# A change to a kernel

A Trainium2 kernel in raw Bass. Each change is traced through the code before it is run; then its result is given, and at the end why.

## The inputs

From the reference program:

~~~python
D_MODEL = 2048
BATCH = 1
SEQ = 256
DEPTH = 1
GRID_W = 64
CTX_LEN = 256
EPS = 1e-6
MLA_HEADS = 8
MLA_NOPE = 128
MLA_ROPE = 64
MLA_V = 128
MLA_Q_RANK = 512
MLA_KV_RANK = 512
MLA_SCALE = (MLA_NOPE + MLA_ROPE) ** -0.5
ROPE_BASE = 10000.0
NA_HEADS = 4
NA_HEAD_DIM = 128
NA_KH = 8
NA_KW = 16
NA_SCALE = NA_HEAD_DIM ** -0.5
FN_GROUPS = 4
FN_CH = 128
MLA_WIDTH = MLA_HEADS * MLA_V
NA_WIDTH = NA_HEADS * NA_HEAD_DIM
FN_WIDTH = FN_GROUPS * FN_CH
MIX_WIDTH = MLA_WIDTH + NA_WIDTH + FN_WIDTH
IN_SPLITS = (MLA_Q_RANK, MLA_KV_RANK, MLA_ROPE, NA_WIDTH, NA_WIDTH, NA_WIDTH, FN_WIDTH)
IN_COLS = sum(IN_SPLITS)
D_FF = 5632
CONV_W = 3
Q_BLOCK = 128
HEAD_DIM = 64
A_Q_HEADS = 16
A_KV_HEADS = 4
A_GROUP = A_Q_HEADS // A_KV_HEADS
WINDOW = 128
B_HEADS = 16
BLOCK = 128
D_FF_2 = ((8 * D_MODEL // 3 + 255) // 256) * 256
A_Q_W = A_Q_HEADS * HEAD_DIM
A_KV_W = A_KV_HEADS * HEAD_DIM
B_W = B_HEADS * HEAD_DIM
IN_WIDTH = sum(IN_SPLITS_2)
_drawn_inputs = setup_inputs
def setup_inputs(seed=0):
    out = dict(first_inputs(seed))
    for name, value in second_inputs(seed + 1).items():
        if name != "x":
            out[name + "_2"] = value
    return out
def setup_inputs(seed=0):
    import zlib
    import numpy as np
    out = dict(_drawn_inputs(seed))
    spreads = {}
    factors = {'g_attn': 7.577,
     'g_ffn': 3.292,
     'g_q': 8.0,
     'g_kv': 8.0,
     'na_rpb': 8.0,
     'conv_b': 4.058,
     'norm_mix_g_2': 5.144,
     'sink_logits_2': 17.777,
     'norm_ffn_g_2': 4.065,
     'norm_final_g_2': 7.653}
    for name, (base, spread) in spreads.items():
        noise = np.random.default_rng([zlib.crc32(name.encode()), seed]).standard_normal(out[name].shape)
        drawn = base * np.exp(spread * noise) if base else spread * noise
        out[name] = __import__('jax').numpy.asarray(drawn.astype(out[name].dtype))
    for name, factor in factors.items():
        out[name] = (out[name] * factor).astype(out[name].dtype)
    return out
~~~

## The kernel

This version passes the check below. Parts that the changes do not touch are left out, as marked.

~~~python
from contextlib import ExitStack
import numpy as np
import concourse.bass as bass
from concourse import mybir
F32 = mybir.dt.float32
F32R = mybir.dt.float32r
ALU = mybir.AluOpType
ACT = mybir.ActivationFunctionType
AX_X = mybir.AxisListType.X
P = 128
D = 2048
T = 256
KT = D // P
FF = 5632
FT = FF // P
R = 4
RR = 6
LEAD = R
LAG = 2
CH = 1024
GW = 512
CPG = KT // 2
EPS = 1e-6
BIG = 1e30
MLA_H, NOPE, ROPE, VD, RANK = 8, 128, 64, 128, 512
RT = RANK // P
MLA_SCALE = (NOPE + ROPE) ** -0.5
NA_H, NA_ROWS, GRID_W, NA_KH, NA_KW = 4, 4, 64, 8, 16
NA_SCALE = 128 ** -0.5
FN_G = 4
HEADS = MLA_H + NA_H
A_H, A_KV, B_H, HD = 16, 4, 16, 64
PAIRS = A_H // 2
# ... lines 34 to 38 left out
for _name, _n in (("b_first", 4 * KT), ("b_late", 4 * KT), ("g_attn", KT), ("g_ffn", KT),
                  ("g_q", RT), ("g_kv", RT), ("conv_w", 3 * 2 * FT), ("conv_b", 2 * FT),
                  ("g_final", KT), ("g_mix2", KT), ("g_ffn2", KT), ("g_final2", KT),
                  ("sink", 2 * A_H), ("eps", 1)):
# ... lines 43 to 53 left out
for _s, _n in (("kn", CPG), ("vn", CPG), ("uqn", 4), ("uqr", 2), ("ukn", 4), ("ukv", 4), ("f", CPG), ("qn", CPG),
               ("out", 4 * CPG), ("up", 22 * CPG), ("down", 2 * FT),
               ("qa", 2 * CPG), ("kva", CPG), ("qkb", 4 * CPG), ("vb", 2 * CPG), ("gates", 8 * CPG),
               ("bra", 16), ("brb", 16), ("out2", 4 * CPG), ("up2", 22 * CPG), ("down2", 2 * FT)):
# ... lines 58 to 60 left out
BASE = {s: AT[(s, 0)] for s in dict.fromkeys(q[0] for q in CHUNKS)}
# ... lines 62 to 65 left out
for _s, _per in (("kn", 2), ("vn", 2), ("ukn", 2), ("ukv", 2), ("qn", 2), ("f", 2)):
# ... lines 67 to 85 left out
FIRST_EXTRA = {}
_n = 0
for _c in range(N_CHUNKS):
    FIRST_EXTRA[_c] = _n
# ... lines 90 to 97 stand in the diff
for _s, _n in (("out", 8), ("up", 88), ("down", 16), ("qa", 8), ("kva", 2), ("qkb", 16),
               ("bra", 16), ("brb", 16), ("out2", 16), ("up2", 88), ("down2", 16)):
    SUMS[_s] = N_SUMS
    N_SUMS += _n
O2_AT = {7: (0, 1), 8: (2,), 9: (3, 4, 5, 6, 7)}
ROWS = {}
N_ROWS = 0
for _s, _n in (("kva", 2), ("vb", 4)):
    ROWS[_s] = N_ROWS
    N_ROWS += _n
NORM = {}
_t = 0
for _i, (_s, _n) in enumerate((("ffn", KT), ("fin", KT), ("mix2", KT), ("ffn2", KT), ("fin2", KT))):
# ... lines 111 to 119 left out
    for half, where in enumerate((pos // GRID_W, pos % GRID_W)):
# ... lines 121 to 152 left out
def two_blocks(nc, stream, cvec_d, c_bc_d, vecs_d, xc_d, x_d, rpb, w_fnet, base_tab, rope_tab, dft_tab, na_mask,
               stick_tab, dist_tab, outT):
    ctx = ExitStack()
    with ctx:
        def sem(name):
            return ctx.enter_context(nc.semaphore(name))
# ... lines 159 to 168 left out
        hi, _ = place("hi", [P, R, CH], F32R)
        lo, _ = place("lo", [P, R, CH], F32R)
        x, home = place("x", [P, KT, T])
        tmp, tmp_at = place("tmp", [P, 4, T])
        base, _ = place("base", [P, 2 * P + 2])
        ident, ones, pick = base[:, 0:P], base[:, P:2 * P], base[0:4, 2 * P:2 * P + 2]
# ... lines 175 to 191 left out
        pair, both_at = place("pair", [P, KT, 2, T], F32R)
        reg = top[0]
        assert reg + 96 * K1 <= nc.sbuf_usable_end, reg + 96 * K1 - nc.sbuf_usable_end
        both, _ = place("both", [P, KT, 2, 2, T], F32R, both_at)
# ... lines 196 to 200 left out
        qn, _ = place("qn", [P, NA_H, T], at=reg + 48 * K1)
# ... lines 202 to 207 left out
        qnope, _ = place("qnope", [P, MLA_H, T], at=home)
# ... lines 209 to 216 left out
        of_raw, _ = place("of_raw", [P, FN_G, T], at=reg + 88 * K1)
        hid, _ = place("hid", [P, FT, 2, T], F32R, reg)
        sq_acc, _ = place("sq_acc", [P, 2, 2, T], at=reg + 88 * K1)
        sq_slot, _ = place("sq_slot", [P, 2, 2, T], at=reg + 92 * K1)
        gate, _ = place("gate", [P, 4, T], at=reg + 88 * K1)
        val, _ = place("val", [P, 4, T], at=reg + 92 * K1)
        qa, _ = place("qa", [P, PAIRS, T], at=reg)
        ka, _ = place("ka", [P, 2, T], at=reg + 8 * K1)
        va, _ = place("va", [P, 2, A_KV * HD], at=reg + 10 * K1)
        qkb, _ = place("qkb", [P, 2 * PAIRS, T], at=reg + 12 * K1)
# ... lines 227 to 237 left out
        ps = ctx.enter_context(nc.psum_tensor("ps", [P, 8, 512], F32))
# ... lines 239 to 241 left out
        def half(bank, i):
            return ps[:, bank, i * T:(i + 1) * T]
# ... lines 244 to 254 left out
        hi_ready, lo_ready, weights_used, extra_used = sem("hi_ready"), sem("lo_ready"), sem("weights_used"), sem("extra_used")
# ... lines 256 to 271 left out
        flipped, flips_copied, mixed = sem("flipped"), sem("flips_copied"), sem("mixed")
        bias_masked = sem("bias_masked")
        fn_copied = sem("fn_copied")
        o_raw, om_hi, om_lo, on_hi, on_lo, of_hi, of_lo = (sem("o_raw"), sem("om_hi"), sem("om_lo"), sem("on_hi"),
                                                           sem("on_lo"), sem("of_hi"), sem("of_lo"))
        uv_done, uv_copied, spec_done, spec_copied, fn_done = (sem("uv_done"), sem("uv_copied"), sem("spec_done"),
                                                              sem("spec_copied"), sem("fn_done"))
        sums_ready, rows_copied, resid = sem("sums_ready"), sem("rows_copied"), sem("resid")
        sq_piece, sq_added, sq_sum, mix_ms, x_between = (sem("sq_piece"), sem("sq_added"), sem("sq_sum"), sem("mix_ms"),
# ... lines 281 to 288 left out
        sw_scores, sw_biased, sw_max, sw_neg = sem("sw_scores"), sem("sw_biased"), sem("sw_max"), sem("sw_neg")
        sw_exps, sw_sum, sw_probs, sw_flip, sw_flipc = (sem("sw_exps"), sem("sw_sum"), sem("sw_probs"),
                                                       sem("sw_flip"), sem("sw_flipc"))
        sb_z, sb_zb, sb_ln, sb_sp, sb_suffix, sb_d, sb_a = (sem("sb_z"), sem("sb_zb"), sem("sb_ln"), sem("sb_sp"),
# ... lines 293 to 298 stand in the diff
        def split_view(part, c, k, n):
            return part[:, c % R, 0:k * n].rearrange("p (k n) -> p k n", k=k)
        def split_hi(e, a, b):
            for c in range(a, min(b, N_CHUNKS)):
                p = POS[("weights", c)]
                e.wait_ge(landed[p % RR], 16 * (p // RR + 1))
                if c >= R:
                    e.wait_ge(weights_used, c - R + 1)
                if CHUNKS[c][0] == "kr":
                    src = raw_of(p)[:, 0:CH // 2].rearrange("p (k n) -> p k n", n=ROPE)
                    dst = hi[:, c % R, :].rearrange("p (k j n) -> p k j n", j=2, n=ROPE)
                    e.activation(dst[:, :, 0], src, ACT.Copy)
                    e.activation(dst[:, :, 1], src, ACT.Copy).then_inc(hi_ready, 1)
                else:
                    e.activation(hi[:, c % R, :], raw_of(p), ACT.Copy).then_inc(hi_ready, 1)
        def split_lo(e, a, b):
            for c in range(a, min(b, N_CHUNKS)):
                p = POS[("weights", c)]
                e.wait_ge(hi_ready, c + 1)
                if CHUNKS[c][0] == "kr":
                    src = raw_of(p)[:, 0:CH // 2].rearrange("p (k n) -> p k n", n=ROPE)
                    dst = lo[:, c % R, :].rearrange("p (k j n) -> p k j n", j=2, n=ROPE)
                    top_ = hi[:, c % R, :].rearrange("p (k j n) -> p k j n", j=2, n=ROPE)
                    e.tensor_tensor(dst[:, :, 0], src, top_[:, :, 0].bitcast(F32), ALU.subtract)
                    e.tensor_tensor(dst[:, :, 1], src, top_[:, :, 1].bitcast(F32), ALU.subtract).then_inc(lo_ready, 1)
                else:
                    e.tensor_tensor(lo[:, c % R, :], raw_of(p), hi[:, c % R, :].bitcast(F32), ALU.subtract)\
                        .then_inc(lo_ready, 1)
                for i in range(FIRST_EXTRA[c], FIRST_EXTRA[c] + EXTRA.get(c, 0)):
                    late_dot(e, i)
# ... lines 329 to 344 left out
        def group(e, c0, n_chunks, kpc, w, jobs, need=None):
            for ch in range(n_chunks):
                c = c0 + ch
                e.wait_ge(lo_ready, c + 1)
                for k in range(kpc):
                    kt = ch * kpc + k
                    if need is not None:
                        need(kt)
                    last = jobs(kt, split_view(hi, c, kpc, w)[:, k], split_view(lo, c, kpc, w)[:, k],
                                kt == 0, kt == n_chunks * kpc - 1)
                last.then_inc(weights_used, 1)
        def features(e, bank, whi, wlo, act, first, last):
            out = ps[:, bank, :]
            both_ = act.rearrange("p s t -> p (s t)")
            if first:
                e.matmul(out, whi, both_, start=True, stop=False)
                return e.matmul(out[:, T:2 * T], wlo, act[:, 0, :], start=False, stop=False)
            e.matmul(out[:, T:2 * T], wlo, act[:, 0, :], start=False, stop=False)
            return e.matmul(out, whi, both_, start=False, stop=last)
        def three(e, out, whi, wlo, ahi, alo, first, last):
            e.matmul(out, whi, ahi, start=first, stop=False, skip_group_check=True)
            e.matmul(out, whi, alo, start=False, stop=False, skip_group_check=True)
            return e.matmul(out, wlo, ahi, start=False, stop=last, skip_group_check=True)
# ... lines 368 to 371 left out
        def tok(tt):
            return slice(tt * P, (tt + 1) * P)
        @block.sync
        def _(e):
            e.dma_start(cvec[:], cvec_d).then_inc(s_c, 16)
            e.dma_start(base[:], base_tab).then_inc(s_base, 16)
            def load(p):
                if p >= RR:
                    kind, i = SEQ[p - RR]
                    if kind == "weights":
                        e.wait_ge(lo_ready, i + 1)
# ... lines 383 to 398 left out
                load(p)
            ov = outT.rearrange("(t p) n -> p t n", p=P)
            for i in range(4):
                e.wait_ge(scaled, NORM["fin2"][0] + 4 * (i + 1))
# ... lines 403 to 409 stand in the diff
                e.wait_ge(sq_added, n - 1)
            if scale is None:
                e.activation(sq_slot[:, n % 2], src, ACT.Square).then_inc(sq_piece, 1)
            else:
                e.activation(sq_slot[:, n % 2, 0], src[:, 0], ACT.Square, scale=scale[:, 0:1])
                e.activation(sq_slot[:, n % 2, 1], src[:, 1], ACT.Square, scale=scale[:, 1:2]).then_inc(sq_piece, 1)
        def add_square(e, n, acc, first, apart=1):
            e.wait_ge(sq_piece, n + 1)
            if first:
                e.tensor_copy(acc, sq_slot[:, n % 2]).then_inc(sq_added, 1)
            else:
                e.wait_ge(sq_added, n + 1 - apart)
                e.tensor_tensor(acc, acc, sq_slot[:, n % 2], ALU.add).then_inc(sq_added, 1)
        def sum_squares(e, n, acc, bank):
            e.wait_ge(sq_added, n)
            for k in range(2):
                m = e.matmul(ps[:, bank, 0:T], ones, acc[:, k, :], start=(k == 0), stop=(k == 1))
            m.then_inc(sq_sum, 1)
        def root(e, name):
            idx, n = NORM[name][2], NORM[name][3]
            e.wait_ge(sq_sum, N_SUM[name])
# ... lines 431 to 439 left out
        def norm_scale(e, name, t, src, g, slot=0, out=None):
            if out is None:
                out = tmp[:, t % 4, :]
            e.scalar_tensor_tensor(out=out, in0=src, scalar=g, in1=rinv[:, slot, :], op0=ALU.mult, op1=ALU.mult)\
                .then_inc(scaled, 1)
        PAIRED = {}
        _n = 0
        for _s in ("ffn", "mix2", "ffn2"):
            PAIRED[_s] = _n
# ... lines 449 to 456 stand in the diff
                if t:
                    next_split(e, name, t - 1, split_hi)
                e.wait_ge(scaled, NORM[name][0] + t + 1)
                b = 0.0 if shift is None else shift(t)
                e.activation(pair[:, t, 0, :], tmp[:, t % 4, :], ACT.Copy if shift is None else ACT.Identity, bias=b)\
                    .then_inc(norm_hi, 1)
            next_split(e, name, KT - 1, split_hi)
        def norm_lo_part(e, name, t, shift=None):
            e.wait_ge(norm_hi, PAIRED[name] + t + 1)
            h = pair[:, t, 0, :].bitcast(F32)
            if shift is None:
                e.tensor_tensor(pair[:, t, 1, :], tmp[:, t % 4, :], h, ALU.subtract).then_inc(norm_lo, 1)
            else:
                e.scalar_tensor_tensor(out=pair[:, t, 1, :], in0=tmp[:, t % 4, :], scalar=shift(t), in1=h,
                                       op0=ALU.add, op1=ALU.subtract).then_inc(norm_lo, 1)
# ... lines 472 to 480 left out
        GT1, SH2, SC2, GT2 = (KT * i for i in range(4))
        def shift2(t):
            return late[:, SH2 + t:SH2 + t + 1]
        RES = {"out": 0, "down": 16, "out2": 32, "down2": 48}
        @block.gpsimd
        def _(e):
# ... lines 487 to 496 left out
            e.tensor_tensor(sq_acc[:, 0], sq_slot[:, 0], sq_slot[:, 1], ALU.add).then_inc(c_added, 1)
            for m in range(1, RT):
                e.wait_ge(c_sq, 2 + m + 1)
                e.wait_ge(c_added, m)
                e.tensor_tensor(sq_acc[:, 1], sq_acc[:, 1], sq_slot[:, (m - 1) % 2], ALU.add).then_inc(c_added, 1)
        @block.scalar
        def _(e):
# ... lines 504 to 506 left out
            e.activation(csplit[:, :, 0:2], csil[:], ACT.Copy).then_inc(csplit_hi, 1)
# ... lines 508 to 532 left out
            for kt in range(KT):
                to = mod_end(kt) + 4
# ... lines 535 to 545 left out
            to = BASE["kn"] + 2
# ... lines 547 to 570 left out
            e.activation(kre[0:64, 1, :], ps[0:64, 6, T:2 * T], ACT.Copy).then_inc(kr_copied, 1)
            e.activation(kro[64:P, 1, :], ps[64:P, 6, T:2 * T], ACT.Copy).then_inc(kr_copied, 1)
            at = upto(at, "kn", CPG - 1)
            e.wait_ge(weights_used, BASE["kn"] + CPG)
            for m in range(4):
                e.activation(kn[:, m], by_two(ps[:, (7, 0, 1, 2)[m], :]), ACT.Copy).then_inc(kn_copied, 1)
            at = upto(at, "vn", 5)
            e.wait_ge(c_stat, 1)
            e.activation(std[:], half(7, 0), ACT.Sqrt, bias=vec("eps"), scale=1.0 / RANK).then_inc(c_std, 1)
# ... lines 580 to 586 left out
            e.wait_ge(weights_used, BASE["vn"] + CPG)
            for tt in range(4):
                e.activation(vn[:, tt, :], ps[:, 3 + tt, :], ACT.Copy).then_inc(vn_copied, 1)
# ... lines 590 to 595 left out
            for gg in range(2):
                e.wait_ge(weights_used, BASE["ukv"] + 2 * (gg + 1))
# ... lines 598 to 609 left out
            N = 2 * HEADS
            for n in range(N + 2):
                h, t = n // 2, n % 2
                if n == 2 * CPG:
                    e.wait_ge(weights_used, BASE["qn"] + CPG)
                    e.activation(qn[:, 0:2, :], by_two(ps[:, 1, :]), ACT.Copy).then_inc(qn_copied, 1)
                    e.activation(qn[:, 2:4, :], by_two(ps[:, 2, :]), ACT.Copy).then_inc(qn_copied, 1)
                if n < N:
                    e.wait_ge(negmax, n + 1)
                    if n >= 4:
                        e.wait_ge(flipped, n - 3)
                    src = ps[:, 3 + n % 3, :] if h < MLA_H else prob[:, h % 2, t, :]
# ... lines 622 to 637 stand in the diff
                    if n == CPG:
                        e.wait_ge(weights_used, BASE["f"] + CPG)
                        for tt in range(2):
                            e.activation(f_sb[:, tt, :], ps[:, 1 + tt, :], ACT.Copy).then_inc(f_copied, 1)
                    at = upto(at, "qn", n - CPG + 1)
                elif n in OUT_STEP:
                    at = upto(at, "out", OUT_STEP[n] + 1)
                if n in (9, 10, 11, 12):
                    e.wait_ge(uv_done, n - 8)
                    e.activation(uv[:, n - 9, :], ps[:, 7, :], ACT.Copy).then_inc(uv_copied, 1)
# ... lines 648 to 651 left out
                if n == 21:
                    e.wait_ge(om_lo, 4)
                    e.dma_start(x[:], x_d).then_inc(x_again, 16)
                if 1 <= n <= N:
# ... lines 656 to 658 left out
                    if hh >= 2:
                        e.wait_ge(mixed, hh - 1)
                    e.activation(probT[:, hh % 2, :, (i % 2) * P:(i % 2 + 1) * P],
                                 ps[:, 6, :].rearrange("p (k q) -> p k q", k=4), ACT.Copy).then_inc(flips_copied, 1)
                if n >= 3 and n % 2:
                    hh = (n - 3) // 2
                    e.wait_ge(mixed, hh + 1)
                    if hh < MLA_H:
# ... lines 667 to 672 stand in the diff
                e.preload_act_table_set("sqrt_and_others")
                for g in range(4):
                    to = min(b + (g + 1) * size + LEAD + CPG, end - 1)
                    split_hi(e, at, to)
                    at = max(at, to)
                    squares_of(g)
                split_hi(e, end - 1, end)
            def resid_squares(stage, n):
                def squares_of(g):
                    for i in range(2):
                        e.wait_ge(resid, RES[stage] + 4 * g + 2 * i + 2)
                        square(e, n + 2 * g + i, x[:, 4 * g + 2 * i:4 * g + 2 * i + 2, :])
                return squares_of
            def resid_squares_twice(g):
                for i in range(2):
                    e.wait_ge(resid, RES["down"] + 4 * g + 2 * i + 2)
# ... lines 689 to 695 stand in the diff
            def ffn(s_up, s_down, n_ffn, conv):
                def turn(j):
                    b = BASE[s_up] + TURN * j
                    u = SUMS[s_up] + 8 * j
                    def centre_tap(group_, buf, m):
                        f = FT * group_ + m + 4 * j
                        e.activation(buf[:, m, :], tmp[:, m, :], ACT.Identity, bias=vec("conv_b", f),
                                     scale=vec("conv_w", 2 * FT + f)).then_inc(centre, 1)
                    def hidden(m):
                        e.wait_ge(prod, 44 * n_ffn + m + 1 + 4 * j)
                        e.activation(hid[:, 4 * j + m, 0, :], val[:, m, :], ACT.Copy).then_inc(hid_hi, 1)
                    for m in range(4):
                        c = b + LEAD + CPG + 2 * m
                        split_hi(e, c, c + 2)
                        e.wait_ge(sums_ready, u + m + 1)
                        if conv:
                            centre_tap(0, gate, m)
                        else:
                            e.activation(gate[:, m, :], tmp[:, m, :], ACT.Silu).then_inc(silu_done, 1)
                    for m in range(4):
                        c = b + LEAD + 2 * CPG + 2 * m
                        split_hi(e, c, c + 2)
                        if conv:
                            e.wait_ge(sides, 2 * m + 2 + 16 * j)
                            e.activation(gate[:, m, :], gate[:, m, :], ACT.Silu).then_inc(silu_done, 1)
                            e.wait_ge(sums_ready, u + 4 + m + 1)
# ... lines 722 to 734 left out
            e.wait_ge(sq_added, SQ["ffn2"])
            e.dma_start(dist[:], dist_tab).then_inc(s_dist, 16)
            for g in range(2):
                for m in range(4):
                    e.wait_ge(sums_ready, SUMS["qa"] + 4 * g + m + 1)
                    e.activation(qa[:, 4 * g + m, :], tmp[:, m, :], ACT.Copy, scale=HD ** -0.5).then_inc(tmp_read, 1)
# ... lines 741 to 837 left out
        def _(e):
# ... lines 839 to 873 left out
            to = BASE["kn"] + 2
# ... lines 875 to 880 left out
            for m in range(RT):
                e.wait_ge(ckv_hi, m + 1)
                e.scalar_tensor_tensor(out=ckvn[:, m, 1, :], in0=ps[:, 2 + m, :], scalar=vec("g_kv", m),
                                       in1=ckvn[:, m, 0, :].bitcast(F32), op0=ALU.mult, op1=ALU.subtract).then_inc(ckv_lo, 1)
# ... lines 885 to 891 left out
            e.tensor_tensor(tmp[:, 1, :], tmp[:, 0, :], cos, ALU.mult).then_inc(kr_mul, 1)
            e.wait_ge(kr_turned, 1)
            e.tensor_tensor(tmp[:, 2, :], half(2, 0), sin, ALU.mult).then_inc(kr_mul, 1)
            e.wait_ge(kr_mul, 2)
            e.tensor_tensor(kre[0:64, 0, :], tmp[0:64, 1, :], tmp[0:64, 2, :], ALU.add).then_inc(kr_roped, 1)
            e.tensor_tensor(kro[64:P, 0, :], tmp[64:P, 1, :], tmp[64:P, 2, :], ALU.add).then_inc(kr_roped, 1)
# ... lines 898 to 905 left out
            for g in range(6):
                if g < 4:
                    e.wait_ge(weights_used, BASE["uqn"] + g + 1)
                    dst = qnope[:, 2 * g:2 * g + 2, :]
                else:
                    e.wait_ge(weights_used, BASE["uqr"] + 2)
# ... lines 912 to 917 left out
            for g in range(4):
                e.wait_ge(weights_used, BASE["ukn"] + g + 1)
# ... lines 920 to 923 left out
                if g == 1:
                    for b in range(2):
                        e.wait_ge(q_turned, 2 * b + 2)
                        q = qrope[:, 2 * b:2 * b + 2, :]
                        e.tensor_tensor(tmp[:, 2 * b:2 * b + 2, :], by_two(ps[:, 3 + b, :]),
                                        sin.unsqueeze(1).to_broadcast([P, 2, T]), ALU.mult).then_inc(q_sin, 1)
                        e.tensor_tensor(q, q, cos.unsqueeze(1).to_broadcast([P, 2, T]), ALU.mult).then_inc(q_cos, 1)
                        e.wait_ge(q_sin, b + 1)
                        e.wait_ge(q_cos, b + 1)
                        e.tensor_tensor(q, q, tmp[:, 2 * b:2 * b + 2, :], ALU.add).then_inc(q_roped, 1)
# ... lines 934 to 941 stand in the diff
                    if h >= MLA_H:
                        if n == 2 * MLA_H:
                            e.wait_ge(bias_masked, NA_H)
                        e.wait_ge(flipped, n - 3)
                        pb = prob[:, h % 2, t, :]
                        e.scalar_tensor_tensor(out=pb[:, 0:T], in0=bk[:, 0:T], scalar=NA_SCALE,
                                               in1=bias[:, h - MLA_H, t, :], op0=ALU.mult, op1=ALU.add)\
                            .then_inc(biased, 1)
                        e.tensor_scalar(pb[:, T:2 * T], bk[:, T:2 * T], NA_SCALE, None, ALU.mult).then_inc(biased, 1)
                        e.wait_ge(biased, 2 * (n - 2 * MLA_H + 1))
# ... lines 952 to 955 left out
                    e.tensor_scalar(small[:, 24 + n:25 + n], small[:, n:n + 1],
                                    -(MLA_SCALE if h < MLA_H else 1.0), None, ALU.mult).then_inc(negmax, 1)
# ... lines 958 to 969 left out
                if n < N:
                    e.wait_ge(exps, n + 1)
                    e.reciprocal(small[:, 72 + n:73 + n], small[:, 48 + n:49 + n]).then_inc(recips, 1)
                    e.wait_ge(recips, n + 1)
                    pb = prob[:, h % 2, t, :]
                    e.tensor_scalar(pb, pb, small[:, 72 + n:73 + n], None, ALU.mult).then_inc(probs, 1)
# ... lines 976 to 986 stand in the diff
                    e.tensor_tensor(pair[:, HEADS + c:HEADS + c + 2, 1, :], of_raw[:, c:c + 2, :],
                                    pair[:, HEADS + c:HEADS + c + 2, 0, :].bitcast(F32), ALU.subtract).then_inc(of_lo, 1)
                if n >= 2 * MLA_H + 3 and n % 2:
                    hh = (n - 3) // 2
                    e.wait_ge(on_hi, hh - MLA_H + 1)
                    e.tensor_tensor(pair[:, hh, 1, :], half(0, hh % 2), pair[:, hh, 0, :].bitcast(F32), ALU.subtract)\
                        .then_inc(on_lo, 1)
            late_bias(e, "gt1")
            def sum_out(bank, out):
                e.tensor_reduce(out, ps[:, bank, :].rearrange("p (s t) -> p t s", s=2), AX_X, ALU.add)\
                    .then_inc(sums_ready, 1)
            def add_onto_x(t, src, gt):
                g = 1.0 if gt is None else late[:, gt + t:gt + t + 1]
                e.scalar_tensor_tensor(out=x[:, t, :], in0=src, scalar=g, in1=x[:, t, :], op0=ALU.mult, op1=ALU.add)\
                    .then_inc(resid, 1)
            def residual(stage, n, t, m, gt):
                e.wait_ge(sums_ready, SUMS[stage] + n + 1)
                add_onto_x(t, tmp[:, m, :], gt)
# ... lines 1005 to 1009 left out
            def onto_x(at, stage, size, gt, end, squared_):
                b = BASE[stage]
                for g in range(4):
                    to = min(b + (g + 1) * size + LEAD, end - 1)
                    split_lo(e, at, to)
                    at = max(at, to)
                    e.wait_ge(weights_used, b + (g + 1) * size)
                    for m in range(4):
                        if g:
                            e.wait_ge(resid, RES[stage] + 4 * (g - 1) + m + 1)
                        sum_out(4 * (g % 2) + m, tmp[:, m, :])
                        if m:
                            residual(stage, 4 * g + m - 1, 4 * g + m - 1, m - 1, gt)
                        split_lo(e, at, min(at + 2, end - 1))
                        at = min(at + 2, end - 1)
# ... lines 1025 to 1051 stand in the diff
                    e.scalar_tensor_tensor(out=ffn_gain[:], in0=late[:, SC2:SC2 + KT], scalar=1.0,
# ... lines 1053 to 1059 stand in the diff
                def turn(j):
                    b = BASE[s_up] + TURN * j
                    u = SUMS[s_up] + 8 * j
                    def taps(group_, buf, m):
                        f = FT * group_ + m + 4 * j
                        e.wait_ge(centre, 4 * group_ + m + 1 + 8 * j)
                        e.scalar_tensor_tensor(out=buf[:, m, 1:T], in0=tmp[:, m, 0:T - 1], scalar=vec("conv_w", f),
# ... lines 1067 to 1071 left out
                    def product(m):
# ... lines 1073 to 1076 left out
                        else:
                            e.wait_ge(sums_ready, u + 4 + m + 1)
# ... lines 1079 to 1085 left out
                    e.wait_ge(weights_used, b + CPG)
# ... lines 1087 to 1095 left out
                    e.wait_ge(weights_used, b + 2 * CPG)
# ... lines 1097 to 1122 left out
            e.scalar_tensor_tensor(out=rinv[:, 1, :], in0=ps[:, STAT["mix2"], 0:T], scalar=1.0 / D, in1=rinv[:, 1, :],
                                   op0=ALU.mult, op1=ALU.mult).then_inc(mix_ms, 1)
# ... lines 1125 to 1268 left out
        def _(e):
# ... lines 1270 to 1297 left out
            def first(kt):
# ... lines 1299 to 1301 left out
                whi, wlo = hi[:, c % R], lo[:, c % R]
# ... lines 1303 to 1461 left out
            def mix(h):
# ... lines 1463 to 1472 left out
                m.then_inc(mixed, 1)
            def qn_chunk(i):
                c = BASE["qn"] + i
                e.wait_ge(lo_ready, c + 1)
# ... lines 1477 to 1482 left out
                r.then_inc(weights_used, 1)
            def f_chunk(i):
                c = BASE["f"] + i
                e.wait_ge(lo_ready, c + 1)
# ... lines 1487 to 1493 left out
                r.then_inc(weights_used, 1)
# ... lines 1495 to 1505 left out
            def fourier_channels(a):
# ... lines 1507 to 1510 left out
                for i in range(2):
                    for s in range(2):
                        m = e.matmul(half(7, i), dft_c[:, s * P:(s + 1) * P], uv[:, 2 * a + i, s * T:(s + 1) * T],
                                     start=(s == 0), stop=(s == 1))
                m.then_inc(spec_done, 1)
            def fourier_weights(a):
                if a == 0:
                    e.wait_ge(spec_copied, 2)
                else:
                    e.wait_ge(fn_copied, 1)
# ... lines 1521 to 1530 stand in the diff
                    elif kt < HEADS:
                        e.wait_ge(on_lo, kt - MLA_H + 1)
                    else:
                        e.wait_ge(of_lo, (kt - HEADS) // 2 + 1)
                    for m in range(4):
# ... lines 1536 to 1542 stand in the diff
                    fourier_weights(1)
                if n < N:
                    score(n)
                if n < CPG:
# ... lines 1547 to 1549 left out
                elif n in OUT_STEP:
                    out_chunk(OUT_STEP[n])
                if n in (9, 10, 11, 12):
                    fourier_tokens(n - 9)
                if n in (13, 14):
                    fourier_channels(n - 13)
                if n == 15:
# ... lines 1557 to 1565 stand in the diff
                        r = features(e, banks[m], whi[:, m * P:(m + 1) * P], wlo[:, m * P:(m + 1) * P], act(kt), first_, last)
                    return r
                return jobs
            def px(kt):
                return pair[:, kt]
            def po(kt):
                return pair[:, 2 * OUT_K[kt // 2] + kt % 2]
            def normed(name):
                return lambda kt: e.wait_ge(norm_lo, PAIRED[name] + kt + 1)
            e.wait_ge(exps, N)
            e.wait_ge(flips_copied, N)
            group(e, BASE["out"] + CPG, CPG, 2, GW, wide((3, 4, 5, 6), po))
            e.wait_ge(on_lo, NA_H)
            e.wait_ge(resid, 4)
            group(e, BASE["out"] + 2 * CPG, CPG, 2, GW, wide((7, 0, 1, 2), po))
            e.wait_ge(sums_ready, SUMS["out"] + 2)
            def last_out(kt, whi, wlo, first_, last):
                for m in range(4):
                    a = po(kt)
# ... lines 1585 to 1592 stand in the diff
                    for g in range(2):
                        e.wait_ge(sums_ready, SUMS[s_up] - 4 + 4 * g + 8 * j)
                        group(e, BASE[s_up] + (2 * j + g) * CPG, CPG, 2, GW, wide(range(4 * g, 4 * g + 4), px),
                              need=normed(name) if j == 0 and g == 0 else None)
                def hidden(kt):
                    e.wait_ge(hid_lo, 44 * n_ffn + kt + 1)
                for g in range(4):
                    e.wait_ge(sums_ready, SUMS[s_down] - 4 + 4 * g)
                    b = 4 * (g % 2)
                    group(e, BASE[s_down] + g * FT // 2, FT // 2, 2, GW, wide(range(b, b + 4), lambda kt: hid[:, kt]),
# ... lines 1603 to 1610 stand in the diff
            e.wait_ge(sums_ready, SUMS["qa"] + 4)
            def kva_jobs(kt, whi, wlo, first_, last):
                for m in range(2):
                    features(e, m, whi[:, m * P:(m + 1) * P], wlo[:, m * P:(m + 1) * P], px(kt), first_, last)
                for tt in range(2):
                    r = tokens(e, ps[:, 2 + tt, 0:T], whi[:, T:2 * T], wlo[:, T:2 * T], px(kt)[:, 0, tok(tt)],
                               px(kt)[:, 1, tok(tt)], first_, last)
                return r
            group(e, BASE["kva"], CPG, 2, GW, kva_jobs)
            e.wait_ge(sums_ready, SUMS["qa"] + 8)
            for g in range(4):
                if g == 1:
                    e.wait_ge(rows_copied, ROWS["kva"] + 2)
                e.wait_ge(sums_ready, SUMS["qkb"] - 4 + 4 * g)
                b = 4 - 4 * (g % 2)
                group(e, BASE["qkb"] + g * CPG, CPG, 2, GW, wide(range(b, b + 4), px))
            e.wait_ge(sums_ready, SUMS["qkb"] + 12)
# ... lines 1628 to 1634 left out
            e.wait_ge(sums_ready, SUMS["qkb"] + 16)
# ... lines 1636 to 1639 left out
            def bra_chunk(c):
                jobs = wide((0, 1, 2, 3), px)
                e.wait_ge(lo_ready, BASE["bra"] + c + 1)
                e.wait_ge(o2_lo, c + 1)
                for k in range(2):
                    kt = 2 * c + k
                    last = jobs(kt, split_view(hi, BASE["bra"] + c, 2, GW)[:, k],
                                split_view(lo, BASE["bra"] + c, 2, GW)[:, k], kt == 0, kt == PAIRS - 1)
                last.then_inc(weights_used, 1)
            def gate_chunks(g, a, b):
# ... lines 1650 to 1653 left out
                for ch in range(a, b):
                    c = BASE["gates"] + g * CPG + ch
                    e.wait_ge(lo_ready, c + 1)
                    for k in range(2):
                        kt = 2 * ch + k
                        whi, wlo = split_view(hi, c, 2, GW)[:, k], split_view(lo, c, 2, GW)[:, k]
                        for m in range(4):
# ... lines 1661 to 1666 left out
                            last = e.matmul(out, wlo[:, w], pair[:, kt, 0, :], start=False, stop=(kt == KT - 1),
# ... lines 1668 to 1767 left out
            for br, stage in enumerate(("bra", "brb")):
                for g in range(0 if br else 1, 4):
                    if br or g >= 2:
                        e.wait_ge(sums_ready, SUMS[stage] + 4 * (g - 1))
# ... lines 1772 to 1775 left out
                    group(e, BASE[stage] + 4 * g, 4, 2, GW, wide(range(b, b + 4), lambda kt: pair[:, 8 * br + kt]),
                          need=split_mix)
            e.wait_ge(sums_ready, SUMS["brb"] + 12)
            for g in range(4):
                e.wait_ge(sums_ready, SUMS["out2"] - 4 + 4 * g)
# ... lines 1781 to 1789 stand in the diff
    wide = np.zeros(rpb.shape[:2] + (2 * GRID_W - 1,), rpb.dtype)
    o = GRID_W - NA_KW
    wide[:, :, o:o + 2 * NA_KW - 1] = rpb
    return np.stack([wide[:, :, GRID_W - 1 - w:2 * GRID_W - 1 - w] for w in range(GRID_W)])
def lay_stream(g):
# ... lines 1795 to 1805 left out
    qa = w_in2[:, 0:A_H * HD].reshape(D, 2, 2, 4, HD).transpose(0, 1, 3, 2, 4).reshape(D, A_H * HD)
# ... lines 1807 to 1894 left out
~~~

## The check

Each version is built for the chip and then run in the instruction-level simulator with its race detector on. The run must end, and the outputs must be finite and agree with the reference within bounds. A version can fail by a data race, a semaphore race, a deadlock, NaN or inf, wrong values, a read of memory that it has not written, or a refusal by the build. The simulator fills memory that was never written with NaN and refuses most reads of bytes that still belong to an earlier tile. The race detector takes semaphore waits and drains, with what follows from them, as order. Queue order serves between TensorE's matmuls and transposes, except in the row-tile case below; on another engine it does not order a compute instruction's write after an earlier compute instruction's read, whatever the distance. It also counts as data races, when nothing orders them, two engines on one PSUM bank and 32-partition quadrant, reads included; two matmuls from different row tiles of one tiling mode into one bank and quadrant; and two Pool instructions in which different Q7 cores both read or both write the same 16 partitions, the cores being counted from each operand's start partition. A wait on an engine's compute instruction covers its earlier compute instructions. Most reads of SBUF or PSUM bytes last written under another tensor's name are refused, padding included.

## Change 1, to the kernel above

~~~diff
--- before.py
+++ after.py
@@ -90,8 +90,9 @@
     _n += EXTRA.get(_c, 0)
 OUT_K = [0, 2, 1, 3, 6, 7, 4, 5]
 TURN = 2 * CPG
-OUT_STEP = {16: 0, 17: 1, 18: 2, 19: 3, 20: 4, 21: 5, 24: 6}
-OM_STEP = {16: (0, 2), 18: (1, 3)}
+OUT_STEP = {16: 0, 17: 1, 18: 2, 19: 3, 21: 4, 23: 5, 24: 6}
+OM_HI_STEP = {12: 0, 14: 2, 15: 1, 18: 3}
+OM_LO_STEP = {12: 0, 14: 2, 18: 3}
 OM_ORDER = {0: 1, 2: 2, 1: 3, 3: 4}
 SUMS = {}
 N_SUMS = 0
@@ -293,6 +294,7 @@
                                                            sem("sb_suffix"), sem("sb_d"), sem("sb_a"))
         sb_step = sem("sb_step")
         mixed2, o2_raw, o2_hi, o2_lo = sem("mixed2"), sem("o2_raw"), sem("o2_hi"), sem("o2_lo")
+        out_column, out_last_square = sem("out_column"), sem("out_last_square")
         block = ctx.enter_context(nc.Block())
         def raw_of(p):
             return raw[:, p % RR, :]
@@ -403,7 +405,7 @@
                 e.dma_start(ov[:, 4 * i:4 * i + 4, :], x[:, 4 * i:4 * i + 4, :]).then_inc(stored, 16)
             e.wait_ge(stored, 64)
         STAT = {"ffn": 0, "fin": 0, "mix2": 1, "ffn2": 0, "fin2": 0}
-        SQ = {"ffn": 0, "fin": 8, "ffn2": 24, "fin2": 32}
+        SQ = {"ffn": 0, "fin": 7, "ffn2": 23, "fin2": 31}
         N_SUM = {"ffn": 1, "fin": 2, "ffn2": 4, "fin2": 5}
         def square(e, n, src, scale=None):
             if n >= 2:
@@ -449,8 +451,8 @@
             _n += NORM[_s][3]
         AFTER_NORM = {"ffn": "up", "mix2": "qa", "ffn2": "up2"}
         def next_split(e, name, t, split):
-            if t >= 5 and t % 2:
-                c = BASE[AFTER_NORM[name]] + LEAD + (t - 5) // 2
+            if t >= (3 if name == "ffn" else 5) and t % 2:
+                c = BASE[AFTER_NORM[name]] + LEAD - 1 + (t - 3) // 2
                 split(e, c, c + (1 if t < KT - 1 else 3))
         def norm_hi_part(e, name, shift=None):
             for t in range(KT):
@@ -622,16 +624,15 @@
                     e.activation(prob[:, h % 2, t, :], src, ACT.Exp, bias=small[:, 24 + n:25 + n],
                                  scale=MLA_SCALE if h < MLA_H else 1.0,
                                  accum_out=small[:, 48 + n:49 + n]).then_inc(exps, 1)
-                if n in OM_STEP:
-                    for c in OM_STEP[n]:
-                        if c % 2:
-                            e.wait_ge(mixed, MLA_H)
-                        e.wait_ge(o_raw, 2 * c + 2)
-                        e.activation(pair[:, 2 * c:2 * c + 2, 0, :], qnope[:, 2 * c:2 * c + 2, :], ACT.Copy).then_inc(om_hi, 1)
-                if n in (18, 19):
-                    c = 2 * (n - 18)
+                if n in OM_HI_STEP:
+                    c = OM_HI_STEP[n]
+                    e.wait_ge(weights_used, BASE["qn"] + 4)
+                    e.wait_ge(o_raw, 2 * c + 2)
+                    e.activation(pair[:, 2 * c:2 * c + 2, 0, :], qnope[:, 2 * c:2 * c + 2, :], ACT.Copy).then_inc(om_hi, 1)
+                if n == 17:
                     e.wait_ge(fn_copied, 2)
-                    e.activation(pair[:, HEADS + c:HEADS + c + 2, 0, :], of_raw[:, c:c + 2, :], ACT.Copy).then_inc(of_hi, 1)
+                    for c in (0, 2):
+                        e.activation(pair[:, HEADS + c:HEADS + c + 2, 0, :], of_raw[:, c:c + 2, :], ACT.Copy).then_inc(of_hi, 1)
                 if n < CPG:
                     at = upto(at, "f", n + 1)
                 elif n < 2 * CPG:
@@ -667,6 +668,29 @@
                         e.activation(qnope[:, hh, :], half(0, hh % 2), ACT.Copy).then_inc(o_raw, 1)
                     else:
                         e.activation(pair[:, hh, 0, :], half(0, hh % 2), ACT.Copy).then_inc(on_hi, 1)
+            def out_squares(g):
+                for i in range(2):
+                    t = 4 * g + 2 * i
+                    if t < KT - 2:
+                        e.wait_ge(resid, RES["out"] + t + 2)
+                        square(e, SQ["ffn"] + 2 * g + i, x[:, t:t + 2, :])
+                    else:
+                        e.wait_ge(sq_added, SQ["ffn"] + 6)
+                        for a in range(2):
+                            e.wait_ge(resid, RES["out"] + t + a + 1)
+                            e.activation(sq_slot[:, 1, a], x[:, t + a, :], ACT.Square).then_inc(out_last_square, 1)
+            def out_onto_x(at):
+                b = BASE["out"]
+                end = b + 4 * CPG
+                e.preload_act_table_set("sqrt_and_others")
+                for g in range(3):
+                    to = min(b + (g + 1) * CPG + LEAD + CPG, end)
+                    split_hi(e, at, to)
+                    at = max(at, to)
+                    out_squares(g)
+                split_hi(e, at, end + 2)
+                out_squares(3)
+                split_hi(e, end + 2, end + 3)
             def onto_x(at, stage, size, squares_of):
                 b = BASE[stage]
                 end = b + 4 * size + LEAD
@@ -689,7 +713,7 @@
                     t = 4 * g + 2 * i
                     square(e, SQ["fin"] + 2 * (2 * g + i), x[:, t:t + 2, :])
                     square(e, SQ["fin"] + 2 * (2 * g + i) + 1, x[:, t:t + 2, :], vec("g_final", t, 2))
-            onto_x(at, "out", CPG, resid_squares("out", SQ["ffn"]))
+            out_onto_x(at)
             e.dma_start(stick[:], stick_tab).then_inc(s_stick, 16)
             root(e, "ffn")
             norm_hi_part(e, "ffn", shift2)
@@ -934,8 +958,15 @@
                 at = upto(at, "ukn", g + 1)
             at = upto(at, "ukv", 4)
             N = 2 * HEADS
+            def om_low(c):
+                e.wait_ge(om_hi, OM_ORDER[c])
+                e.wait_ge(mixed, MLA_H if c % 2 else MLA_H // 2)
+                e.tensor_tensor(pair[:, 2 * c:2 * c + 2, 1, :], qnope[:, 2 * c:2 * c + 2, :],
+                                pair[:, 2 * c:2 * c + 2, 0, :].bitcast(F32), ALU.subtract).then_inc(om_lo, 1)
             for n in range(N + 2):
                 h, t = n // 2, n % 2
+                if n == 18:
+                    om_low(1)
                 if n < N:
                     e.wait_ge(scores, n + 1)
                     bk = ps[:, 3 + n % 3, :]
@@ -976,11 +1007,8 @@
                 if n in (13, 14):
                     e.wait_ge(spec_done, n - 12)
                     e.tensor_copy(spec[:, 2 * (n - 13):2 * (n - 13) + 2, :], by_two(ps[:, 7, :])).then_inc(spec_copied, 1)
-                if n in OM_STEP:
-                    for c in OM_STEP[n]:
-                        e.wait_ge(om_hi, OM_ORDER[c])
-                        e.tensor_tensor(pair[:, 2 * c:2 * c + 2, 1, :], qnope[:, 2 * c:2 * c + 2, :],
-                                        pair[:, 2 * c:2 * c + 2, 0, :].bitcast(F32), ALU.subtract).then_inc(om_lo, 1)
+                if n in OM_LO_STEP:
+                    om_low(OM_LO_STEP[n])
                 if n in (18, 19):
                     c = 2 * (n - 18)
                     e.wait_ge(of_hi, n - 17)
@@ -1025,27 +1053,27 @@
                     residual(stage, 4 * g + 3, 4 * g + 3, 3, gt)
                     squared_(g)
                 split_lo(e, end - 1, end)
-            b, end = BASE["out"], BASE["up"] + LEAD
-            for g in range(4):
-                to = min(b + (g + 1) * CPG + LEAD, end - 1)
+            b, end = BASE["out"], BASE["up"]
+            for g in range(3):
+                to = min(b + (g + 1) * CPG + LEAD, end)
                 split_lo(e, at, to)
                 at = max(at, to)
                 e.wait_ge(weights_used, b + (g + 1) * CPG)
                 if g == 0:
                     e.wait_ge(x_again, 16)
                 for m in range(4):
-                    if g in (0, 3):
-                        add_onto_x(4 * g + m, half((1 if g == 0 else 3) + m // 2, m % 2), GT1)
+                    if g == 0:
+                        add_onto_x(m, half(1 + m // 2, m % 2), GT1)
                     else:
                         if g == 2:
                             e.wait_ge(resid, 4 + m + 1)
                         sum_out(((3, 4, 5, 6), (7, 0, 1, 2))[g - 1][m], tmp[:, m, :])
                         if m:
                             residual("out", 4 * (g - 1) + m - 1, 4 * g + m - 1, m - 1, GT1)
-                    if g < 3:
-                        split_lo(e, at, min(at + 2, end - 1))
-                        at = min(at + 2, end - 1)
-                if g in (1, 2):
+                    to = min(at + 2, end)
+                    split_lo(e, at, to)
+                    at = max(at, to)
+                if g:
                     residual("out", 4 * g - 1, 4 * g + 3, 3, GT1)
                 if g == 2:
                     late_bias(e, "second")
@@ -1053,7 +1081,16 @@
                                            in1=vec("g_ffn", 0, KT), op0=ALU.add, op1=ALU.mult).then_inc(late_gain, 1)
                     e.wait_ge(late_gain, 1)
                 squared("ffn")(g)
-            split_lo(e, at, end)
+            split_lo(e, at, end + 2)
+            for m in range(4):
+                if m < 3:
+                    e.wait_ge(out_column, m + 1)
+                else:
+                    e.wait_ge(weights_used, end)
+                add_onto_x(12 + m, half(3 + m // 2, m % 2), GT1)
+                if m == 2:
+                    add_square(e, SQ["ffn"] + 6, sq_acc[:, 0], False)
+            split_lo(e, end + 2, end + 3)
             inv_rms(e, "ffn")
             norm_apply(e, "ffn", lambda t: ffn_gain[:, t:t + 1], shift2)
             def ffn(s_up, s_down, n_ffn, conv, gt, then):
@@ -1521,10 +1558,10 @@
                 for i in range(2):
                     m = e.matmul(half(7, i), wfn[:, 2 * a + i, :], spec[:, 2 * a + i, :], start=True, stop=True)
                 m.then_inc(fn_done, 1)
-            def out_chunk(i):
+            def out_chunk(i, ks=(0, 1)):
                 c = BASE["out"] + i
                 e.wait_ge(lo_ready, c + 1)
-                for k in range(2):
+                for k in ks:
                     kt = 2 * OUT_K[i] + k
                     if kt < MLA_H:
                         e.wait_ge(om_lo, OM_ORDER[kt // 2])
@@ -1536,7 +1573,8 @@
                         r = three(e, half(1 + m // 2, m % 2), split_view(hi, c, 2, GW)[:, k, tok(m)],
                                   split_view(lo, c, 2, GW)[:, k, tok(m)], pair[:, kt, 0], pair[:, kt, 1],
                                   i == 0 and k == 0 and m % 2 == 0, i == CPG - 1 and k == 1)
-                r.then_inc(weights_used, 1)
+                if 1 in ks:
+                    r.then_inc(weights_used, 1)
             N = 2 * HEADS
             for n in range(N + 2):
                 if n == 2 * CPG:
@@ -1557,9 +1595,11 @@
                     fourier_weights(0)
                 if 1 <= n <= N:
                     flip(n - 1)
+                if n == N + 1:
+                    out_chunk(CPG - 1, (0,))
                 if n >= 3 and n % 2:
                     mix((n - 3) // 2)
-            out_chunk(CPG - 1)
+            out_chunk(CPG - 1, (1,))
             def wide(banks, act, n=4):
                 def jobs(kt, whi, wlo, first_, last):
                     for m in range(n):
@@ -1585,8 +1625,24 @@
                     r = three(e, half(3 + m // 2, m % 2), whi[:, tok(m)], wlo[:, tok(m)], a[:, 0], a[:, 1],
                               first_ and m % 2 == 0, last)
                 return r
-            group(e, BASE["out"] + 3 * CPG, CPG, 2, GW, last_out)
-            sum_squares(e, 8, sq_acc[:, 0], STAT["ffn"])
+            group(e, BASE["out"] + 3 * CPG, CPG - 2, 2, GW, last_out)
+            c = BASE["up"] - 2
+            e.wait_ge(lo_ready, c + 2)
+            for m in range(4):
+                for k in range(4):
+                    a = po(KT - 4 + k)
+                    r = three(e, half(3 + m // 2, m % 2), split_view(hi, c + k // 2, 2, GW)[:, k % 2, tok(m)],
+                              split_view(lo, c + k // 2, 2, GW)[:, k % 2, tok(m)], a[:, 0], a[:, 1], False, k == 3)
+                    if m == 3 and k == 1:
+                        r.then_inc(weights_used, 1)
+                r.then_inc(out_column if m < 3 else weights_used, 1)
+            e.wait_ge(sq_added, SQ["ffn"] + 7)
+            for k in range(2):
+                e.matmul(ps[:, STAT["ffn"], 0:T], ones, sq_acc[:, 0, k, :], start=(k == 0), stop=False)
+            for k in range(2):
+                e.wait_ge(out_last_square, k + 1)
+                r = e.matmul(ps[:, STAT["ffn"], 0:T], ones, sq_slot[:, 1, k, :], start=False, stop=(k == 1))
+            r.then_inc(sq_sum, 1)
             def ffn(s_up, s_down, n_ffn, name, stat_no):
                 e.wait_ge(std_ready, stat_no)
                 for j in range(11):
@@ -1603,8 +1659,8 @@
                           need=hidden if g == 0 else None)
                 e.wait_ge(sums_ready, SUMS[s_down] + 16)
             ffn("up", "down", 0, "ffn", NORM["ffn"][2] + 1)
-            sum_squares(e, 24, sq_acc[:, 0], STAT["fin"])
-            sum_squares(e, 24, sq_acc[:, 1], STAT["mix2"])
+            sum_squares(e, SQ["ffn2"], sq_acc[:, 0], STAT["fin"])
+            sum_squares(e, SQ["ffn2"], sq_acc[:, 1], STAT["mix2"])
             for g in range(2):
                 group(e, BASE["qa"] + g * CPG, CPG, 2, GW, wide(range(4 * g, 4 * g + 4), px),
                       need=None if g else normed("mix2"))
@@ -1781,9 +1837,9 @@
                 b = 4 * (g % 2)
                 group(e, BASE["out2"] + g * CPG, CPG, 2, GW, wide(range(b, b + 4), lambda kt: pair2[:, kt]),
                       need=None if g else lambda kt: e.wait_ge(m_lo, kt + 1))
-            sum_squares(e, 32, sq_acc[:, 0], STAT["ffn2"])
+            sum_squares(e, SQ["fin2"], sq_acc[:, 0], STAT["ffn2"])
             ffn("up2", "down2", 1, "ffn2", NORM["ffn2"][2] + 1)
-            sum_squares(e, 40, sq_acc[:, 0], STAT["fin2"])
+            sum_squares(e, SQ["fin2"] + 8, sq_acc[:, 0], STAT["fin2"])
 _ORDER = ("stream", "cvec", "c_bc", "vecs", "xc", "x", "rpb", "w_fnet", "base_tab", "rope_tab", "dft_tab", "na_mask",
           "stick_tab", "dist_tab")
 def toeplitz(rpb):
~~~

### Trace

1. Hunks in order.
 - Tables: `OUT_STEP` moves out chunks 4 and 5 to steps 21 and 23; `OM_STEP` becomes `OM_HI_STEP` and `OM_LO_STEP`.
 - Two semaphores, `out_column` and `out_last_square`.
 - `SQ` offsets drop by one: fin 7, ffn2 23, fin2 31.
 - `next_split` starts at t = 3 for "ffn".
 - Scalar loop: om_hi (`qnope` to `pair` 0..7) at steps 12, 14, 15, 18; of_hi (`pair` 12..15) at step 17.
 - New scalar `out_squares` and `out_onto_x` on `sq_slot`, replacing the `onto_x` call.
 - Vector: `om_low`, called at the top of step 18 and late in steps 12, 14, 18.
 - Vector out stage: three groups, then a tail over banks 3 and 4 gated by `out_column`.
 - PE: `out_chunk(i, ks)`, chunk 7 split in two; the last out group is cut to 6 chunks, then a column-wise block and a four-matmul statistic into bank 0.
 - PE: `sum_squares` counts are taken from `SQ`.

2. Orders of om. om_hi increments at n = 12 (c 0), 14 (c 2), 15 (c 1), 18 (c 3), so the counts are 1, 2, 3, 4, as in `OM_ORDER = {0: 1, 2: 2, 1: 3, 3: 4}`. om_lo goes c 0 at 12, c 2 at 14, c 1 at the top of 18, c 3 late in 18: the same order. Input: c needs `o_raw` 2c+2. Head hh is copied at n = 2hh+3, so heads 1, 5, 3, 7 arrive at n = 5, 13, 9, 17, each before its use.

3. Does an early om_hi overwrite `both` while qn chunks still read it? `both` and `pair` share `both_at`; `both` takes 4 KiB per kt and `pair` 2 KiB. `pair` 0..7 is 16 KiB, that is `both` kt 0..3. `e.wait_ge(weights_used, BASE["qn"] + 4)` needs four qn chunks, which at two kt each cover kt 0..7 (the body of `qn_chunk` is left out). Earlier f chunks precede them on the PE. The vector write inherits the order through `e.wait_ge(om_hi, OM_ORDER[c])`. The removed scalar wait on `mixed` for c 1 protects nothing visible; placements in lines 196 to 216 are left out.

4. Do the steps deadlock? Scalar step 12 waits on qn chunk 3, issued by PE at step 11 before flip(10). PE out chunk 2 at step 18 (kt 2, 3) needs om_lo 3, given by vector at the top of step 18, which needs om_hi 3 from scalar step 15 and `mixed` 8 from PE step 17. Chunk 3 at step 19 needs om_lo 4, late in vector step 18, after scalar's om_hi 4. No cycle appears. Scalar of_hi at step 17 waits on `fn_copied` 2; the copying lines are left out. PE's `fourier_weights(1)` at the top of step 16 waits on `fn_copied` 1, so the first copy cannot follow score(16); the second is not visible.

5. Chunk 7: `out_chunk(CPG - 1, (0,))` at n = 25 waits on lo_ready out+8 before mix(11). Is that chunk split by then? `upto` is left out, but scalar's `upto(at, "kn", CPG - 1)` followed by a wait for all kn chunks shows it runs at least one chunk ahead. `upto(at, "out", 7)` at step 24 therefore reaches out+8. kt is 10, so on_lo 3, which comes from vector step 23. Only the second half increments `weights_used`, so the count is kept.

6. Out stage, ring counts, with b = BASE["out"] and end = b+32. Scalar g 0 splits to b+20 (the last needs weights_used b+16, PE group 1). g 1 goes to b+28 (needs b+24) and g 2 to b+32 (needs b+28, within last_out's chunks b+24..b+29). Then end+2 needs b+30, which the sixth chunk gives. Vector lo goes to 20, 28, 32, then end+2. PE waits for `lo_ready` at c+2 = b+32, which vector reaches inside g 2. The counts close without a cycle.

7. PE tail: c = b+30. For each m, four k are accumulated into `half(3 + m // 2, m % 2)`. That is bank 3 columns 0..255 for m 0, bank 3 columns 256..511 for m 1, bank 4 columns 0..255 for m 2, bank 4 columns 256..511 for m 3. `pair` rows come from `po(12..15)` and weights from chunk c + k//2, consistent with the group. On the chip the earlier stop at kt 11 does not close accumulation: the PSUM page of the Trainium skill says `last_mm` behaves as 0; the matmuls of `three` also pass `skip_group_check=True`. `weights_used` gains one at m 3, k 1 and one at m 3, k 3, reaching end.

8. Who reads these banks, and when? Vector has
 `e.wait_ge(out_column, m + 1)` then `add_onto_x(12 + m, half(3 + m // 2, m % 2), GT1)`.
 Trip m = 0: out_column reaches 1 when PE finishes column 0. PE goes straight on to column 1, twelve matmuls into `half(3, 1)`, with no wait in that loop. Vector then reads `half(3, 0)`. Both touch bank 3 on all four quadrants.
 Question: does anything else hold the vector read until column 1 is done? The preceding vector line is `split_lo(e, at, end + 2)`, which waits on hi_ready. The hi of end+1 waits on weights_used b+30, given before the column block starts. Nothing orders column 1 before the read, and nothing on the PE waits for resid 13.
 Trip m = 1: out_column 2 covers columns 0 and 1; PE is then on bank 4, so this read is apart.
 Trip m = 2: out_column 3 covers column 2, while PE writes column 3 into `half(4, 1)`; vector reads `half(4, 0)`. This is the same conflict on bank 4.
 Trip m = 3: weights_used end covers all.
 The PSUM page states that disjoint columns of one bank and quadrant still collide and that the hardware does not arbitrate. The check counts it as a data race, reads included. The removed arrangement waited for the whole group: `e.wait_ge(weights_used, b + (g + 1) * CPG)` came before any read in g 3.

9. Squares, briefly. Piece 6 uses sq_slot[0] after sq_added 5; the halves at t 14 and 15 write sq_slot[1] after sq_added 6, when piece 5 has been added. PE waits on sq_added 7 (vector's m == 2 add) and on each `out_last_square`. The statistic's start is set once, so sums accumulate over four matmuls. Bank 0 was last read by g 2's `sum_out`, before the later sq_added. Piece 7 of "fin" rewrites slot 1 long after `sq_sum` was waited on by `root`. All these close.

10. `next_split`: for ffn t = 3 gives up+3, t = 5 gives up+4, and t = 15 gives up+9 with three chunks, ending at up+12. Scalar and vector stop at end+3 beforehand, so no chunk is missed or repeated. For the other norms t = 5 gives LEAD, as before.

11. Ranking: the bank sharing in step 8 is present on every schedule, since no semaphore links column 1 to the read of column 0, nor column 3 to the read of column 2. No deadlock or wrong count was found before it; the second `fn_copied` is only unseen. The forecast is a data race: vector's read of `half(3, 0)` against PE's matmuls into `half(3, 1)`, then the same pair on bank 4.

Verdict before the run: it fails with a data race (chance of passing: 4 in 100).

### Result

The version failed with a data race.

~~~text
PsumBankConflict: PSUM bank conflict (core 0): DVE READ(ps) and the earlier PE WRITE(ps) both use PSUM bank 3, partitions 0-31, and nothing orders them: the earlier instruction is PE instruction #2817 and engine DVE is only synchronized with PE instructions through #2805.
Prior Instruction I-14225 :  PE Matmult out=[dt.float32@ps_set+1792:[[4096, 128], [1, 256]]] in=[dt.float32r@pair_70_set+5632:[[8192, 128], [1, 256]], dt.float32r@lo_51_set+3712:[[4096, 128], [1, 128]]] start_tensor_calc=False stop_tensor_calc=True tile_size=(128, 128) tile_position=(0, 0)  update:S[out_column]++1
Current Instruction I-7420 : DVE TensorScalarPtr wait:S[out_column]>=1 out=[dt.float32@x_52_set+3072:[[4096, 128], [1, 256]]] in=[dt.float32@ps_set+1536:[[4096, 128], [1, 256]], dt.float32@late_63_set+12:[[64, 128], [1, 1]], dt.float32@x_52_set+3072:[[4096, 128], [1, 256]]] op0=AluOpType.mult reverse0=False op1=AluOpType.add reverse1=False apply_transpose=False is_tensor_scalar_addr=False is_scalar_tensor_tensor=True is_tensor_tensor_scan=False negate_second_output=False  update:S[resid]++1
~~~

## Trying a fix

Step 8 found this fault. DVE's read at `ps` offset 1536, `half(3, 0)`, waits for `out_column` 1, PE #2805; #2817, twelve matmuls later, ends column 1 at 1792, `half(3, 1)`. Here the reads are given whole-bank waits; the `half(4, 0)` read is mended too.

~~~diff
--- before.py
+++ after.py
@@ -1084,6 +1084,6 @@
             split_lo(e, at, end + 2)
             for m in range(4):
-                if m < 3:
-                    e.wait_ge(out_column, m + 1)
+                if m < 2:
+                    e.wait_ge(out_column, 2)
                 else:
                     e.wait_ge(weights_used, end)
~~~

Both bank 3 reads now follow column 1, and both bank 4 reads follow column 3 through `weights_used` at `end`. PE finishes all four columns without waiting for vector, so no cycle arises. The third `out_column` increment follows the two counted ones on the PE and is harmless. Risk remains in what this fault hid: the split statistic, the shifted `SQ` counts in left-out lines, and the later stages. Chance of passing: 86 in 100.

The patched version passed the check.

The run confirms that the patch cures the race on bank 3; the bank 4 pair was never reported, though its read now waits too. It was not run on a chip. The patch gives up the overlap of column 0's residual with column 1 and of column 2's with column 3: the reads go by bank, so the third `out_column` increment has no waiter. The bank 3 reads may still overlap the matmuls into bank 4. The `SQ` risk named in the forecast, which concerned left-out lines, did not show.

## Why change 1 failed

The rule is the one step 8 takes from the PSUM page: TensorE and VectorE need an order for each bank and quadrant, and disjoint columns do not provide one. Before the change, the wait on `weights_used` for the whole group ordered all four reads.

A chip would be exposed too: the PSUM page reports PSUM_COLLISION and mostly wrong data for a read overlapping a TensorE write.

The trace in hindsight. Step 8 decided it: it named the pair, the bank, the missing order and the twelve matmuls, and the message confirms the m = 0 case. The bank 4 pair at m = 2 was not reached by the failing run; the patched version orders it as well. Step 3 (body of `qn_chunk`, placements), step 4 (`fn_copied`) and step 5 (`upto`) rested on left-out lines. The patched version keeps those parts unchanged and passes, so the check finds no fault in them.

To carry over. When a change signals completion per output column instead of per group, check whether the next column's matmuls share the PSUM bank and quadrant being read. Disjoint columns of one bank do not separate TensorE from VectorE.
